# A change to a kernel

A Trainium2 kernel in Tile for eight cores. Each change is traced through the code before it is run; then its result is given, and at the end why.

## The inputs

From the reference program:

~~~python
D_MODEL = 1024
BATCH = 1
SEQ = 256
DEPTH = 2
GRID_W = 64
CTX_LEN = 256
N_MIXERS = 2
N_POOL_LAYERS = (DEPTH + 1) // 2
N_DELTA_LAYERS = DEPTH // 2
NORM_EPS = 1e-6
POOL_WINDOWS = (2, 4, 8, 16)
N_POOL_GROUPS = 4
POOL_GROUP = D_MODEL // N_POOL_GROUPS
DN_HEADS = 8
DN_HEAD_DIM = D_MODEL // DN_HEADS
DN_CONV = 5
DN_CHUNK = 64
PEER_HEADS = 8
PEER_KEY_DIM = 256
PEER_N_KEYS = 128
PEER_N_EXPERTS = PEER_N_KEYS ** 2
PEER_TOPK = 16
PEER_BLOCK = 128
kernel_name = "hybrid_pool_deltanet_peer_dit"
_drawn_inputs = setup_float32
def setup_float32(seed: int = 0) -> dict:
    key = jax.random.key(0)
    ks = jax.random.split(key, 24)
    D = D_MODEL
    f32 = jnp.float32
    nrm = lambda k, shape, s: jax.random.normal(k, shape, f32) * s
    dt = jnp.exp(jax.random.uniform(ks[13], (N_DELTA_LAYERS, 2, DN_HEADS), f32,
                                    minval=float(np.log(1e-3)), maxval=float(np.log(1e-1))))
    return {
        "x": nrm(ks[0], (BATCH, SEQ, D), 1.0),
        "c": nrm(ks[1], (BATCH, D), 1.0),
        "ctx": nrm(ks[2], (BATCH, CTX_LEN, D), 1.0),
        "c_ctx": nrm(ks[3], (D,), 1.0),
        "mod_w": nrm(ks[4], (DEPTH, D, 6 * D), 0.5 * D ** -0.5),
        "mod_b": nrm(ks[5], (DEPTH, 6 * D), 0.02),
        "norm1_g": 1.0 + nrm(ks[6], (DEPTH, D), 0.02),
        "norm2_g": 1.0 + nrm(ks[7], (DEPTH, D), 0.02),
        "pool_w": nrm(ks[8], (N_POOL_LAYERS, N_POOL_GROUPS, POOL_GROUP, POOL_GROUP), POOL_GROUP ** -0.5),
        "pool_scale": 1.0 + nrm(ks[9], (N_POOL_LAYERS, D), 0.1),
        "dn_w_in": nrm(ks[10], (N_DELTA_LAYERS, D, 4 * D + 4 * DN_HEADS), D ** -0.5),
        "dn_conv_w": nrm(ks[11], (N_DELTA_LAYERS, DN_CONV, 3 * D), DN_CONV ** -0.5),
        "dn_a_log": jnp.log(jax.random.uniform(ks[12], (N_DELTA_LAYERS, 2, DN_HEADS), f32, minval=1.0, maxval=16.0)),
        "dn_dt_bias": dt + jnp.log(-jnp.expm1(-dt)),
        "dn_norm_g": 1.0 + nrm(ks[14], (N_DELTA_LAYERS, DN_HEAD_DIM), 0.02),
        "dn_w_out": nrm(ks[15], (N_DELTA_LAYERS, D, D), D ** -0.5),
        "peer_wq": nrm(ks[16], (DEPTH, D, PEER_HEADS * PEER_KEY_DIM), D ** -0.5),
        "peer_keys": nrm(ks[17], (DEPTH, PEER_HEADS, 2, PEER_N_KEYS, PEER_KEY_DIM // 2), (PEER_KEY_DIM // 2) ** -0.5),
        "peer_u": nrm(ks[18], (DEPTH, PEER_N_EXPERTS, D), D ** -0.5),
        "peer_v": nrm(ks[19], (DEPTH, PEER_N_EXPERTS, D), 0.5),
        "final_g": 1.0 + nrm(ks[20], (D,), 0.02),
    }
def setup_float32(seed=0):
    import zlib
    import numpy as np
    out = dict(_drawn_inputs(seed))
    spreads = {}
    factors = {'ctx': 3.055,
     'c_ctx': 4.378,
     'norm1_g': 4.146,
     'norm2_g': 3.287,
     'dn_norm_g': 8.0,
     'final_g': 2.952}
    for name, (base, spread) in spreads.items():
        noise = np.random.default_rng([zlib.crc32(name.encode()), seed]).standard_normal(out[name].shape)
        drawn = base * np.exp(spread * noise) if base else spread * noise
        out[name] = __import__('jax').numpy.asarray(drawn.astype(out[name].dtype))
    for name, factor in factors.items():
        out[name] = (out[name] * factor).astype(out[name].dtype)
    return out
def setup_inputs():
    return {k: jnp.asarray(v).astype(jnp.bfloat16) for k, v in setup_float32(0).items()}
~~~

## The kernel

This version passes the check below. Parts that the changes do not touch are left out, as marked.

~~~python
import numpy as np
import ml_dtypes
import concourse.bass as bass
from concourse import mybir
BF = mybir.dt.bfloat16
F32 = mybir.dt.float32
U32 = mybir.dt.uint32
ACT = mybir.ActivationFunctionType
ALU = mybir.AluOpType
AX = mybir.AxisListType
GROUPS = [list(range(8))]
EPS = 1e-6
# ... lines 13 to 64 left out
def _bc(ap, dim, n):
    shape = list(ap.shape)
    v = ap.unsqueeze(dim)
    shape.insert(dim, n)
    return v.to_broadcast(shape)
def kernel(tc, ins, outs):
    nc = tc.nc
    out = outs[0]
    pid = nc.partition_id()
    def dbg(name, ap):
        if DBG is not None:
            DBG(name, ap)
    from contextlib import ExitStack
    es = ExitStack()
    const = es.enter_context(tc.sbuf_pool(name="const", bufs=1))
    wp = es.enter_context(tc.sbuf_pool(name="weights", bufs=1))
    pers = es.enter_context(tc.sbuf_pool(name="pers", bufs=1))
    work = es.enter_context(tc.sbuf_pool(name="work", bufs=2))
    ps = es.enter_context(tc.psum_pool(name="ps", bufs=4))
    accp = es.enter_context(tc.psum_pool(name="accp", bufs=1))
    def psum(name="ps"):
        return ps.tile([128, 512], F32, name=name, tag="ps")
    def psum_bf(name="psb"):
        return ps.tile([128, 1024], BF, name=name, tag="ps")
    cin = const.tile([16, 128], BF, name="cin")
    nc.sync.dma_start(out=cin[0:8, :], in_=ins["c"][0, :].rearrange("(k p) -> k p", p=128))
    nc.scalar.dma_start(out=cin[8:16, :], in_=ins["c_ctx"][:].rearrange("(k p) -> k p", p=128))
    cb_np = _consts_bf()
    cbd = nc.inline_tensor(cb_np, name="cbf")
# ... lines 94 to 101 stand in the diff
    nc.sync.dma_start(out=modb[:], in_=ins["mod_b"][:, :].rearrange("l (j c) -> (l j) c", c=128))
    xin = pers.tile([128, 4, 1024], BF, name="xin", tag="slP0")
    xs = pers.tile([128, 4, 1024], BF, name="xs", tag="slP1")
    xT = pers.tile([128, 8, 512], BF, name="xT", tag="slQ0")
    pT = pers.tile([128, 8, 512], BF, name="pT", tag="slQ1")
    pm = pers.tile([128, 4, 2, 2, 256], BF, name="pm", tag="slR0")
    sq = pers.tile([128, 8, 512], BF, name="sq", tag="slR1")
# ... lines 109 to 115 left out
    al = const.tile([128, 3, 16], BF, name="al")
    cf_np = _consts_f()
    cfd = nc.inline_tensor(cf_np, name="cff")
    cf = const.tile([128, cf_np.shape[1]], F32, name="cf")
    identf, trif, trib, onesf = [cf[:, i * 128:(i + 1) * 128] for i in range(4)]
    pm_np = _pool_mats()
    pmd = nc.inline_tensor(pm_np, name="poolm")
# ... lines 123 to 129 stand in the diff
        kr = work.tile([128, 2, 128], BF, name="kraw", tag="kraw")
        nc.sync.dma_start(out=kr[:], in_=ins["peer_keys"][l, 0].rearrange("p k d -> k p d"))
        kraw[l] = kr
    def keys_T(l):
        kr = kraw[l]
        kp = psum_bf("kps")
        for p in range(2):
            nc.tensor.transpose(kp[:, p * 128:(p + 1) * 128], kr[:, p, :], identb)
        keysT[l] = wp.tile([128, 2, 128], F32, name=f"keysT{l}", tag="keysT")
        nc.vector.tensor_copy(keysT[l][:], kp[:, 0:256].rearrange("d (p k) -> d p k", p=2))
    def load_u(l, es_=range(16), on_act=lambda e: e % 2 == 1):
# ... lines 141 to 148 stand in the diff
            dst = uT[l][:, :, e * 128:(e + 1) * 128]
            src = tp[:].rearrange("d (k e) -> d k e", k=8)
            if on_act(e):
                nc.scalar.copy(dst, src)
            else:
                nc.vector.tensor_copy(dst, src)
    def load_v(l):
        vt[l] = wp.tile([128, 16, 1024], BF, name=f"vt{l}", tag="vt")
        for g in range(8):
            nc.sync.dma_start(out=vt[l][:, 2 * g:2 * g + 2, :],
                              in_=ins["peer_v"][l, g * 256:(g + 1) * 256, :].rearrange("(e p) d -> p e d", p=128))
# ... lines 160 to 165 left out
    cps = psum_bf("cps")
# ... lines 167 to 176 left out
    g1 = [gcol[:, 0:8], gcol[:, 8:16]]
    g2 = [gcol[:, 16:24], gcol[:, 24:32]]
# ... lines 179 to 186 left out
    def mods(l):
        mp = psum("mps")
        for j in range(6):
            for k in range(8):
                nc.tensor.matmul(mp[:, 2 * j:2 * j + 2], modws[:, l, k, j * 128:(j + 1) * 128], sc[:, :, k], start=(k == 0), stop=(k == 7))
        if l == 0:
            gain_cols()
        mrow = const.tile([128, 6, 2], F32, name=f"mrow{l}")
        nc.vector.tensor_tensor(mrow[:], mp[:, 0:12].rearrange("p (j s) -> p j s", s=2), _bc(bcol[:, 6 * l:6 * l + 6], 2, 2), ALU.add)
        if l == 0:
            gate_bulk(mrow)
        mall = pers.tile([128, 8, 12], F32, name=f"mall{l}")
        with tc.collective(replica_groups=GROUPS, shared_outs=[mall[:]], sems=1) as cc:
            (rs,) = cc.sems
            inc = cc.remote_dma_broadcast_einops(mall[:], mrow[:].rearrange("p j s -> p (j s)"), remote_sem=rs, repeat="R p c -> S p R c")
            cc.wait_inc(rs, inc, acquire=[mall[:]])
        modsT[l] = mall[:].rearrange("p r c -> p (r c)").rearrange("p (m k s) -> p s m k", m=6, s=2)
# ... lines 204 to 206 left out
    ss = const.tile([128, 4], F32, name="ss")
    def rsqrt_ms(dst, src, n):
        nc.scalar.activation(dst, src, ACT.Sqrt, scale=1.0 / n, bias=epsc[0:dst.shape[0], :])
        nc.vector.reciprocal(dst, dst)
    def affine_cols(l, which, gains):
        a = pers.tile([128, 2, 8], F32, name=f"aff{l}{which}")
        m = modsT[l]
        nc.vector.tensor_scalar(a[:], m[:, :, which + 1, :], 1.0, None, ALU.add)
        nc.vector.tensor_tensor(a[:], a[:], _bc(gains, 1, 2), ALU.mult)
        return a, m[:, :, which, :]
# ... lines 217 to 228 stand in the diff
                nc.tensor.matmul(sbp[:, (st * 2 + p) * 128:(st * 2 + p + 1) * 128], qb[:, p, st:st + 1].to_broadcast([128, 128]),
# ... lines 230 to 236 stand in the diff
    def finish_scores(l, ntile, qps, sqs, sb, rs_bc):
        n = ntile * 128
        qT = work.tile([128, 2, 512], F32, name="qT", tag="w4")
        nc.scalar.copy(qT[:, 0, 0:n], qps[0][:, 0:n])
        nc.vector.tensor_copy(qT[:, 1, 0:n], qps[1][:, 0:n])
        ssc = accp.tile([128, 512], F32, name="ssc", tag="acc10")
# ... lines 243 to 247 left out
        S = pers.tile([128, 4, 2, 128], F32, name="S", tag="S")
# ... lines 249 to 258 left out
        rbp = accp.tile([128, 512], F32, name="rbp", tag="acc11")
        for a in range(ntile):
            nc.tensor.matmul(rbp[:, a * 128:(a + 1) * 128], rc[:, a:a + 1].to_broadcast([128, 128]), identf, start=True, stop=True)
        nc.scalar.copy(rs_bc[:, 0:n], rbp[:, 0:n])
        dbg(f"S{l}", S[:, 0:ntile])
        return S
    man = tc.manual_schedule(engines={mybir.EngineType.PE, mybir.EngineType.DVE, mybir.EngineType.Activation})
# ... lines 266 to 284 stand in the diff
    nc.vector.tensor_copy(gcol[:], gcol_ps[:, 0:48])
    def pool_mm(k):
        pp = accp.tile([128, 512], F32, name="pp", tag=f"acc{(k // 2) % 2}{k % 2}")
        for s in range(2):
            for kk in range(2):
                nc.tensor.matmul(pp[:, s * 256:(s + 1) * 256], xs[:, 2 * s + kk, k * 128:(k + 1) * 128],
                                 pm[:, k // 2, s, kk, :], start=(kk == 0), stop=(kk == 1))
# ... lines 292 to 297 stand in the diff
    def pooled(k):
        for s in range(2):
            sl = slice(s * 256, (s + 1) * 256)
            if s == 0:
                nc.scalar.mul(pT[:, k, sl], pps[k][:, sl], a1[:, s, k:k + 1])
# ... lines 303 to 307 left out
    hu = pers.tile([128, 8, 512], BF, name="hu", tag="slP0")
    qps = [psum("qp") for p in range(2)]
    def mix(o):
        yp = psum("yp")
        for kk in range(2):
            nc.tensor.matmul(yp[:], poolw[:, o // 2, kk, (o % 2) * 128:(o % 2 + 1) * 128], pT[:, 2 * (o // 2) + kk, :],
                             start=(kk == 0), stop=(kk == 1))
        for s in range(2):
            sl = slice(s * 256, (s + 1) * 256)
            nc.vector.scalar_tensor_tensor(hx[:, o, sl], yp[:, sl], gt[:, s, o:o + 1], xT[:, o, sl], ALU.mult, ALU.add)
        for s in range(2):
            sl = slice(s * 256, (s + 1) * 256)
            nc.scalar.mul(hu[:, o, sl], hx[:, o, sl], a2[:, s, o:o + 1])
        if o % 2:
            nc.gpsimd.tensor_tensor(sq[:, o, :], hx[:, o, :], hx[:, o, :], ALU.mult)
# ... lines 323 to 350 stand in the diff
    hown = pers.tile([128, 8, 4, 16], F32, name="hown")
    nc.vector.tensor_copy(hown[:].rearrange("d k a p -> d (k a) p"),
                          hx[:].rearrange("d k (a r p) -> d (k a) r p", a=4, r=8)[:, :, bass.ds(pid, 1), :].rearrange("d q o p -> d q (o p)"))
    hT = pers.tile([128, 8, 512], BF, name="hT", tag="hT")
    for o in range(8):
        eng = nc.gpsimd if o % 2 else nc.vector
        eng.tensor_tensor(hx[:, o, :], hx[:, o, :], rs_bc[:], ALU.mult)
    for o in range(8):
        nc.scalar.activation(hT[:, o, 0:256], hx[:, o, 0:256], ACT.Identity, scale=a2[:, 0, o:o + 1], bias=b2[:, 0, o:o + 1])
        if o % 2 == 0:
            nc.vector.tensor_scalar(hT[:, o, 256:512], hx[:, o, 256:512], a2[:, 1, o:o + 1], b2[:, 1, o:o + 1], ALU.mult, ALU.add)
        else:
# ... lines 363 to 375 stand in the diff
        I = pers.tile([128, ut, 2, 16], U32, name="I", tag=f"I{u}")
        If = pers.tile([128, ut, 2, 16], F32, name="If", tag=f"If{u}")
        for a in range(ut):
            for p in range(2):
                s2 = work.tile([128, 128], F32, name="s2", tag="s2")
                src = S[:, a0 + a, p, :]
# ... lines 382 to 388 left out
        C = pers.tile([128, ut, NSLOT], F32, name="C", tag=f"C{u}")
        CD = pers.tile([128, ut, NSLOT], F32, name="CD", tag=f"CD{u}")
        for t, src in ((C, V), (CD, If)):
# ... lines 392 to 413 left out
        for a in range(ut):
            for k in range(16):
                junk = work.tile([128, NSLOT], BF, name="jk", tag="jk")
                nc.vector.scalar_tensor_tensor(junk[:], iotab[:, 0:NSLOT], POf[:, a, k:k + 1], CD[:, a, :], ALU.is_equal, ALU.mult,
                                               accum_out=code[:, a, k:k + 1])
# ... lines 419 to 435 left out
        with tc.collective(replica_groups=GROUPS, shared_outs=[pkr[:]], sems=1) as cc:
            (rs,) = cc.sems
            inc = cc.remote_dma_broadcast_einops(pkr[:], pks[:], remote_sem=rs,
# ... lines 439 to 444 stand in the diff
        for h in range(n // 16):
            c = slice(h * 16, (h + 1) * 16)
            A, B = hot[h % 2]
            nc.vector.tensor_tensor(A, iota16[:], _bc(pkr[:, 0, c], 1, 128), ALU.is_equal)
            nc.vector.tensor_tensor(B, iota16[:], _bc(pkr[:, 1, c], 1, 128), ALU.is_equal)
            nc.vector.tensor_tensor(B, B, _bc(pkr[:, 2, c], 1, 128), ALU.mult)
# ... lines 451 to 456 left out
        gr = pers.tile([128, 8, 16, n], BF, name="gr", tag=f"slR{u}")
        with tc.collective(replica_groups=GROUPS, shared_outs=[gr[:]], sems=1) as cc:
            (rs,) = cc.sems
            inc = cc.remote_dma_broadcast_einops(gr[:].rearrange("e s f t -> e s (f t)"), gs[:].rearrange("e s f t -> e s (f t)"),
                                                 remote_sem=rs, rearrange="R e S c -> S e R c")
            cc.wait_inc(rs, inc, acquire=[gr[:]])
        return gr
    def experts_out(l, u, ut, act, gr):
        n = ut * 16
        for e in range(16):
            av = act[:, e, :].rearrange("e (a r p) -> e r a p", a=ut, r=8)
            gv = gr[:, :, e, :].rearrange("e r (a p) -> e r a p", p=16)
            for a in range(ut):
                nc.vector.tensor_tensor(av[:, :, a, :], av[:, :, a, :], gv[:, :, a, :], ALU.mult)
        ysr = pers.tile([128, 2, ut, 1024], BF, name="ysr", tag=f"slP{u}")
        ys, yr = ysr[:, 0], ysr[:, 1]
        ac = [[accp.tile([128, 512], F32, name=f"acc{i}{j}", tag=f"acc{i if ut == 2 else u}{j}") for j in range(2)] for i in range(ut)]
        for e in range(16):
            for a in range(ut):
                for j in range(2):
                    nc.tensor.matmul(ac[a][j][:], act[:, e, a * 128:(a + 1) * 128], vt[l][:, e, j * 512:(j + 1) * 512],
                                     start=(e == 0), stop=(e == 15))
# ... lines 479 to 484 stand in the diff
            (rs,) = cc.sems
            inc = cc.remote_dma_broadcast_einops(yr.rearrange("q a d -> q (a d)"), ys.rearrange("t a d -> t (a d)"),
                                                 remote_sem=rs, rearrange="R (S p) c -> S (R p) c")
            cc.wait_inc(rs, inc, acquire=[yr])
        yf = psum("yf")
        for k in range(8):
            for a in range(ut):
                nc.tensor.matmul(yf[:, k * n + a * 16:k * n + a * 16 + 16], yr[:, a, k * 128:(k + 1) * 128], sel, start=True, stop=True)
        return yf
    def peer(l, ut, S, hrhs, finish_unit, mid):
        T = 2 * ut * 128
# ... lines 496 to 583 stand in the diff
    for q in range(2):
# ... lines 585 to 596 stand in the diff
        v = big[:, boff[0]:boff[0] + n]
        boff[0] += n
        return v
    cT = sub(1536).rearrange("c (j t) -> c j t", j=3)
# ... lines 601 to 627 stand in the diff
    nc.vector.tensor_tensor(ab[:, :, 0, :], ab[:, :, 0, :], _bc(alh[:, 1, :], 2, 4), ALU.add)
    nc.vector.tensor_scalar(ab[:, :, 1, :], ab[:, :, 1, :], -1.0, None, ALU.mult)
    abe = pers.tile([128, 2, 2, 4], F32, name="abe")
    abf = ab[:].rearrange("t r w a -> t (r w a)")
    nc.vector.scalar_tensor_tensor(abe[:].rearrange("t r w a -> t (r w a)"), abf, -1.0, abf, ALU.mult, ALU.max)
    nc.scalar.activation(abe[:], abe[:], ACT.Exp, scale=-1.0)
    nc.scalar.activation(abe[:], abe[:], ACT.Ln, bias=onesf[:, 0:1])
    spl = pers.tile([128, 2, 2, 4], F32, name="spl")
    nc.vector.scalar_tensor_tensor(spl[:].rearrange("t r w a -> t (r w a)"), ab[:].rearrange("t r w a -> t (r w a)"), 0.0,
# ... lines 637 to 669 stand in the diff
        for a in range(4):
            nc.tensor.matmul(stp[:, j * 4 + a:j * 4 + a + 1], sqk[:, j, a * 128:(a + 1) * 128], onesb[:, 0:1], start=True, stop=True)
    for d in range(2):
        nc.tensor.matmul(stp[:, 8 + d * 4:12 + d * 4], (trif, trib)[d], g[:, d, :], start=True, stop=True)
    nc.tensor.matmul(stp[:, 16:24], onesf, g[:].rearrange("t r a -> t (r a)"), start=True, stop=True)
# ... lines 675 to 727 left out
    def fill(q):
# ... lines 729 to 740 left out
        elif q == 3:
            nc.vector.tensor_scalar(rq[:], rq[:], 128.0 ** -0.5, None, ALU.mult)
            nc.gpsimd.tensor_tensor(zs, zs, _bc(ngb[:], 1, 2), ALU.mult)
            for d in range(2):
                for a in range(4):
                    nc.scalar.mul(vb[:, d, a, :], vn[:, a, :], sx[:, 2, d, a:a + 1])
        elif q == 4:
# ... lines 748 to 755 stand in the diff
            yp = psum("yp2")
            for a in range(4):
                nc.tensor.matmul(yp[:, a * 128:(a + 1) * 128], Aof[d][:, l, a, :], Zm[:, d, a, :], start=True, stop=True)
            nc.scalar.copy(Ym[:, d], v4(yp[:]))
        for d in range(2):
            zp2 = psum("zp2")
# ... lines 762 to 781 left out
    vnew = pers.tile([128, 2, 128], BF, name="vnew")
# ... lines 783 to 786 left out
    for step in range(4):
        for d in range(2):
# ... lines 789 to 791 left out
            else:
                wsp = psum("wsp")
                nc.tensor.matmul(wsp[:, 0:128], wTm[:, d, a, :], Sb[:, d, :], start=True, stop=True)
                nc.vector.tensor_tensor(vnew[:, d, :], um[:, d, a, :], wsp[:, 0:128], ALU.subtract)
                vv = vnew[:, d, :]
            if a < 2:
# ... lines 798 to 803 stand in the diff
                if step == 0:
                    nc.vector.tensor_copy(Sb[:, d, :], snp[:, 0:128])
                    nc.scalar.copy(Sf[:, d, :], snp[:, 0:128])
                else:
# ... lines 808 to 815 stand in the diff
    for a in range(2):
        o1 = work.tile([128, 128], F32, name="o1", tag="o1")
        c = slice(a * 128, (a + 1) * 128)
        nc.scalar.mul(o1[:], qsp[0][:, c], sx[:, 3, 0, a:a + 1])
        nc.vector.scalar_tensor_tensor(o1[:], qsp[1][:, c], sx[:, 3, 1, a:a + 1], o1[:], ALU.mult, ALU.add)
        nc.vector.tensor_tensor(o1[:], o1[:], attp[a][:, 0:128], ALU.add)
# ... lines 822 to 830 left out
    with tc.collective(replica_groups=GROUPS, shared_outs=[ofull], sems=1) as cc:
        (rs,) = cc.sems
        inc = cc.remote_dma_broadcast_einops(ofull, oT[:], remote_sem=rs, repeat="R d c -> S d R c")
        cc.wait_inc(rs, inc, acquire=[ofull])
    dbg("ofull", ofull)
    load_v(1)
# ... lines 837 to 843 stand in the diff
        for k in range(8):
            nc.tensor.matmul(wop[:, 0:256], wouts[k // 4][:, k % 4, m * 128:(m + 1) * 128], ofull[:, k, :], start=(k == 0), stop=(k == 7))
        for a in range(2):
            nc.vector.scalar_tensor_tensor(hx2[:, m, a * 128:(a + 1) * 128].rearrange("d (r p) -> d r p", r=8),
                                           wop[:, a * 128:(a + 1) * 128].rearrange("d (r p) -> d r p", r=8), modsT[1][:, 0, 2, m:m + 1],
                                           hxr[:, :, m, a * 16:(a + 1) * 16], ALU.mult, ALU.add)
# ... lines 850 to 864 left out
    def finish1(a, yf):
        tf = work.tile([128, 8, 16], F32, name="tf", tag="tf")
        nc.vector.tensor_tensor(tf[:], yf[:, 0:128].rearrange("d (k t) -> d k t", k=8), _bc(modsT[1][:, 0, 5, :], 2, 16), ALU.mult)
        hv = hown2[:, :, a, :]
# ... lines 869 to 884 left out
        with tc.collective(replica_groups=GROUPS, shared_outs=[fr[:, a]], sems=1) as cc:
            (rs,) = cc.sems
            inc = cc.remote_dma_broadcast_einops(fr[:, a], fs[:], remote_sem=rs, repeat="R q c -> S q R c")
            cc.wait_inc(rs, inc, acquire=[fr[:, a]])
# ... lines 889 to 891 left out
        fr_box.append(wp.tile([16, 2, 8, 1024], BF, name="fr", tag="uT"))
# ... lines 893 to 898 left out
~~~

## The check

Each version is built for the chip and then run in the instruction-level simulator with its race detector on. The run must end, and the outputs must be finite and agree with the reference within bounds. A version can fail by a data race, a semaphore race, a deadlock, NaN or inf, wrong values, a read of memory that it has not written, or a refusal by the build. The simulator fills memory that was never written with NaN and refuses most reads of bytes that still belong to an earlier tile. Tile gives a tile its slot at its first write; tiles of one tag take their slots in the order in which the code first writes them, while other ready work may be reordered; a deadlock over slots is found when the kernel is built. The race detector takes semaphore waits and drains, with what follows from them, as order. Queue order serves between TensorE's matmuls and transposes, except in the row-tile case below; on another engine it does not order a compute instruction's write after an earlier compute instruction's read, whatever the distance. It also counts as data races, when nothing orders them, two engines on one PSUM bank and 32-partition quadrant, reads included; two matmuls from different row tiles of one tiling mode into one bank and quadrant; and two Pool instructions in which different Q7 cores both read or both write the same 16 partitions, the cores being counted from each operand's start partition. A wait on an engine's compute instruction covers its earlier compute instructions. Most reads of SBUF or PSUM bytes last written under another tensor's name are refused, padding included.

## Change 1, to the kernel above

~~~diff
--- before.py
+++ after.py
@@ -94,8 +94,8 @@
     cb = const.tile([128, 400], BF, name="cb")
     nc.scalar.dma_start(out=cb[:], in_=cbd[:, 0:400])
     identb, iotab, onesb, sel = cb[:, 0:128], cb[:, 128:256], cb[:, 256:384], cb[:, 384:400]
-    modwt = wp.tile([128, 12288], BF, name="modwt", tag="vt")
-    modws = modwt[:].rearrange("p (l k c) -> p l k c", l=2, k=8)
+    modwt = wp.tile([128, 16384], BF, name="modwt", tag="vt")
+    modws = modwt[:, 0:12288].rearrange("p (l k c) -> p l k c", l=2, k=8)
     for k in range(2):
         nc.sync.dma_start(out=modws[:, 0, 4 * k:4 * k + 4], in_=ins["mod_w"][0, 512 * k:512 * k + 512].rearrange("(k p) c -> p k c", p=128))
     modb = const.tile([12, 128], BF, name="modb")
@@ -123,7 +123,7 @@
     nc.sync.dma_start(out=pm[:], in_=pmd[:, :].rearrange("p (w s k t) -> p w s k t", w=4, s=2, k=2))
     nc.sync.dma_start(out=cf[:, 0:128], in_=cfd[:, 0:128])
     poolw = pers.tile([128, 4, 2, 256], BF, name="poolw", tag="hT")
-    wq, keysT, uT, vt, kraw = {}, {}, {}, {}, {}
+    wq, keysT, uT, vt, kraw, uraws = {}, {}, {}, {}, {}, {}
     def load_wq(l):
         wq[l] = wp.tile([128, 8, 256], BF, name=f"wq{l}", tag="wq")
         nc.sync.dma_start(out=wq[l][:], in_=ins["peer_wq"][l].rearrange("(k p) c -> p k c", p=128))
@@ -141,8 +141,11 @@
         if l not in uT:
             uT[l] = wp.tile([128, 8, 2048], BF, name=f"uT{l}", tag="uT")
         for e in es_:
-            raw = work.tile([128, 1024], BF, name="uraw", tag="uraw", bufs=3)
-            nc.sync.dma_start(out=raw[:], in_=ins["peer_u"][l, e * 128:(e + 1) * 128, :])
+            if (l, e) in uraws:
+                raw = uraws[l, e]
+            else:
+                raw = work.tile([128, 1024], BF, name="uraw", tag="uraw", bufs=3)
+                nc.sync.dma_start(out=raw[:], in_=ins["peer_u"][l, e * 128:(e + 1) * 128, :])
             tp = psum_bf("ups")
             for k in range(8):
                 nc.tensor.transpose(tp[:, k * 128:(k + 1) * 128], raw[:, k * 128:(k + 1) * 128], identb)
@@ -217,12 +220,14 @@
     def score_bias(l, b, ns):
         bb = pers.tile([128, ns, 8], BF, name=f"bb{l}")
         nc.vector.tensor_copy(bb[:], b[:, 0:ns, :])
+        yield
         qbp = psum("qbp")
         for p in range(2):
             for k in range(8):
                 nc.tensor.matmul(qbp[:, p * 2:p * 2 + ns], wq[l][:, k, p * 128:(p + 1) * 128], bb[:, :, k], start=(k == 0), stop=(k == 7))
         qb = pers.tile([128, 2, 2], F32, name=f"qb{l}")
         nc.vector.tensor_copy(qb[:, :, 0:ns], qbp[:, 0:4].rearrange("d (p s) -> d p s", p=2)[:, :, 0:ns])
+        yield
         sbp = psum("sbp")
         for st in range(ns):
             for p in range(2):
@@ -230,7 +235,7 @@
                                  keysT[l][:, p, :], start=True, stop=True)
         sb = pers.tile([128, 2, 256], F32, name=f"sb{l}", tag="sb")
         nc.vector.tensor_copy(sb[:, 0:ns, :], sbp[:, 0:ns * 256].rearrange("t (s c) -> t s c", s=ns))
-        return sb
+        yield sb
     def q_step(l, qps, hu_k, k):
         for p in range(2):
             nc.tensor.matmul(qps[p][:, 0:hu_k.shape[-1]], wq[l][:, k, p * 128:(p + 1) * 128], hu_k, start=(k == 0), stop=(k == 7))
@@ -266,19 +271,19 @@
     man.__enter__()
     mods(0)
     rstd0 = const.tile([128, 4], F32, name="rstd0")
-    for a in range(4):
+    for a in (0, 2):
         nc.scalar.activation(xs[:, a, :], xin[:, a, :], ACT.Square, accum_out=ss[:, a:a + 1])
+        nc.vector.scalar_tensor_tensor(xs[:, a + 1, :], xin[:, a + 1, :], 1.0, xin[:, a + 1, :], ALU.mult, ALU.mult,
+                                       accum_out=ss[:, a + 1:a + 2])
     def x_transpose(k):
         tp = psum_bf("xtp")
         for a in range(4):
             nc.tensor.transpose(tp[:, a * 128:(a + 1) * 128], xin[:, a, k * 128:(k + 1) * 128], identb)
         nc.vector.tensor_copy(xT[:, k, :], tp[:, 0:512])
-    for k in range(5):
-        x_transpose(k)
     rsqrt_ms(rstd0[:], ss[:], 1024)
     for a in range(4):
         nc.vector.tensor_scalar(xs[:, a, :], xin[:, a, :], rstd0[:, a:a + 1], None, ALU.mult)
-    for k in range(5, 8):
+    for k in range(4):
         x_transpose(k)
     gcol_ps = psum_bf("gps")
     nc.tensor.transpose(gcol_ps[:, 0:48], grow[:], identb[0:48, 0:48])
@@ -292,6 +297,11 @@
         return pp
     pps = [pool_mm(k) for k in range(4)]
     load_wq(0)
+    uextra = pers.tile([128, 2, 1024], BF, name="uextra", tag="S")
+    for e in range(6):
+        raw = modwt[:, 12288 + e * 1024:13312 + e * 1024] if e < 4 else uextra[:, e - 4]
+        nc.sync.dma_start(out=raw, in_=ins["peer_u"][0, e * 128:(e + 1) * 128, :])
+        uraws[0, e] = raw
     a1, _ = affine_cols(0, 0, g1[0])
     gt = pers.tile([128, 2, 8], F32, name="gt")
     nc.vector.tensor_tensor(gt[:], modsT[0][:, :, 2, :], _bc(pscale, 1, 2), ALU.mult)
@@ -323,28 +333,37 @@
         else:
             nc.scalar.activation(sq[:, o, :], hx[:, o, :], ACT.Square)
     a2, b2 = affine_cols(0, 3, g2[0])
+    sbg = score_bias(0, b2, 2)
+    next(sbg)
     pooled(0)
     pooled(1)
     mix(0)
     pooled(2)
     pooled(3)
     mix(1)
+    for k in range(4, 8):
+        x_transpose(k)
     pooled(4)
     pooled(5)
     mix(2)
     pooled(6)
     pooled(7)
+    mix(3)
     keys_T(0)
-    load_u(0, (0,), lambda e: False)
-    for o in range(3, 8):
+    q_step(0, qps, hu[:, 0, :], 0)
+    load_u(0, (0, 1), lambda e: e % 2 == 0)
+    for o in range(4, 8):
         mix(o)
         q_step(0, qps, hu[:, o - 3, :], o - 3)
-        load_u(0, (2 * o - 5, 2 * o - 4) if o < 7 else (), lambda e: e % 2 == 0)
+        if o == 4:
+            next(sbg)
+        elif o == 5:
+            sb0 = next(sbg)
+        load_u(0, ((2, 3), (4, 5), (6, 7), (8,))[o - 4], lambda e: e % 2 == 0)
     nc.vector.tensor_copy(modws[:, 1, 0, 0:1], hx[:, 7, 0:1])
     nc.sync.dma_start(out=modws[:, 1], in_=ins["mod_w"][1].rearrange("(k p) c -> p k c", p=128))
     for o in range(5, 8):
         q_step(0, qps, hu[:, o, :], o)
-    sb0 = score_bias(0, b2, 2)
     dbg("hx", hx[:])
     rs_bc = pers.tile([128, 512], F32, name="rs_bc")
     S0 = finish_scores(0, 4, qps, lambda k: sq[:, k, :], sb0, rs_bc)
@@ -363,13 +382,6 @@
             nc.scalar.activation(hT[:, o, 256:512], hx[:, o, 256:512], ACT.Identity, scale=a2[:, 1, o:o + 1], bias=b2[:, 1, o:o + 1])
     dbg("hT", hT[:])
     man.__exit__(None, None, None)
-    nc.sync.dma_start(out=al[:, 0, :], in_=ins["dn_a_log"][:, :, :].rearrange("o d h -> o (d h)").to_broadcast([128, 16]))
-    nc.sync.dma_start(out=al[:, 1, :], in_=ins["dn_dt_bias"][:, :, :].rearrange("o d h -> o (d h)").to_broadcast([128, 16]))
-    alh = const.tile([128, 2, 2], F32, name="alh")
-    nc.vector.tensor_copy(alh[:], al[:, 0:2, :].rearrange("p x (d h) -> p (x d) h", h=8)[:, :, bass.ds(pid, 1)].rearrange("p (x d) o -> p x (d o)", x=2))
-    nea = const.tile([128, 2], F32, name="nea")
-    nc.scalar.activation(nea[:], alh[:, 0, :], ACT.Exp)
-    nc.vector.tensor_scalar(nea[:], nea[:], -1.0, None, ALU.mult)
     def route(l, u, ut, S):
         a0 = u * ut
         V = pers.tile([128, ut, 2, 16], F32, name="V", tag=f"V{u}")
@@ -439,6 +451,10 @@
                                                  rearrange="R (x k) S c -> S (R k) x c", sizes={"x": 3})
             cc.wait_inc(rs, inc, acquire=[pkr[:]])
         return pkr
+    def warm_sqrt(src):
+        w = work.tile([128, 1], F32, name="warm", tag="warm")
+        nc.vector.tensor_scalar(w[:], src, 0.0, 1.0, ALU.mult, ALU.add)
+        nc.scalar.activation(w[:], w[:], ACT.Sqrt)
     def gate_matrix(l, u, ut, pkr, hot):
         n = ut * 16
         gs = pers.tile([128, 8, 16, n], BF, name="gs", tag=f"slP{u}")
@@ -479,6 +495,8 @@
         for a in range(ut):
             nc.vector.tensor_copy(ys[:, a, 0:512], ac[a][0][:])
             nc.scalar.copy(ys[:, a, 512:1024], ac[a][1][:])
+        if u == (1, 0)[l]:
+            warm_sqrt(ys[:, 0, 0:1])
         if l == 0 and u == 1:
             load_u(1, range(0, 4))
         with tc.collective(replica_groups=GROUPS, shared_outs=[yr], sems=1) as cc:
@@ -496,88 +514,139 @@
         act = [pers.tile([128, 16, ut * 128], BF, name=f"act{u}", tag=f"slQ{u}") for u in range(2)]
         def experts_in(es_):
             for e in es_:
-                if l == 0 and e + 3 < 16 and e + 3 >= 9:
-                    load_u(0, (e + 3,), lambda e: True)
+                if e + 3 < 16 and e + 3 >= 9:
+                    load_u(l, (e + 3,), lambda e: True)
                 up = psum("up")
                 for k in range(8):
                     nc.tensor.matmul(up[:, 0:T], uT[l][:, k, e * 128:(e + 1) * 128], hrhs(k), start=(k == 0), stop=(k == 7))
                 for u in range(2):
                     nc.scalar.activation(act[u][:, e, :], up[:, u * ut * 128:(u + 1) * ut * 128], ACT.Gelu)
         pkr = []
+        cuts = ((0, 8), (8, 15)) if l == 0 else ((0, 9), (9, 16))
         for u in range(2):
-            experts_in(range(6 * u, 6 * u + 6))
+            experts_in(range(*cuts[u]))
             pkr.append(route(l, u, ut, S))
-        experts_in(range(12, 16))
+        experts_in(range(cuts[1][1], 16))
         hots = pers.tile([128, 4, 128, 16], BF, name="hots", tag="slX")
         hot = [(hots[:, 2 * q], hots[:, 2 * q + 1]) for q in range(2)]
         gr = [gate_matrix(l, u, ut, pkr[u], hot if ut == 2 else hot[u:u + 1]) for u in range(2)]
         mid()
-        for u in range(2):
-            finish_unit(u, experts_out(l, u, ut, act[u], gr[u]))
+        if l == 0:
+            for u in range(2):
+                finish_unit(u, experts_out(l, u, ut, act[u], gr[u]))
+        else:
+            yfs = [experts_out(l, u, ut, act[u], gr[u]) for u in range(2)]
+            for u in range(2):
+                finish_unit(u, yfs[u])
+    mods(1)
+    load_v(0)
+    load_wq(1)
+    nc.sync.dma_start(out=cf[:, 128:512], in_=cfd[:, 128:512])
+    nc.sync.dma_start(out=al[:, 0, :], in_=ins["dn_a_log"][:, :, :].rearrange("o d h -> o (d h)").to_broadcast([128, 16]))
+    nc.sync.dma_start(out=al[:, 1, :], in_=ins["dn_dt_bias"][:, :, :].rearrange("o d h -> o (d h)").to_broadcast([128, 16]))
+    alh = const.tile([128, 2, 2], F32, name="alh")
+    nc.vector.tensor_copy(alh[:], al[:, 0:2, :].rearrange("p x (d h) -> p (x d) h", h=8)[:, :, bass.ds(pid, 1)].rearrange("p (x d) o -> p x (d o)", x=2))
+    nea = const.tile([128, 2], F32, name="nea")
+    nc.scalar.activation(nea[:], alh[:, 0, :], ACT.Exp)
+    nc.vector.tensor_scalar(nea[:], nea[:], -1.0, None, ALU.mult)
+    a11, b11 = affine_cols(1, 0, g1[1])
+    a12, b12 = affine_cols(1, 3, g2[1])
+    W = {}
+    def dn_load():
+        slRa = pers.tile([128, 4096], BF, name="slRa", tag="slR0")
+        slRb = pers.tile([128, 4096], BF, name="slRb", tag="slR1")
+        W["slRa"] = slRa
+        W["W4"] = slRa[:].rearrange("d (k j c) -> d k j c", k=8, j=4)
+        W["upad"] = slRb[:, 0:1560].rearrange("c (j s t) -> c j s t", j=3, s=2)
+        W["dgm"] = slRb[:, 1560:3480].rearrange("c (q m) -> c q m", q=15)
+        W["wab"] = slRb[:, 3480:3736].rearrange("d (k q) -> d k q", k=8)
+        cbm = pers.tile([128, 2048], BF, name="cbm", tag="S")
+        nc.sync.dma_start(out=cbm[:], in_=cbd[:, 400:2448])
+        W["lmask"] = [[cbm[:, (d * 7 + l) * 128:(d * 7 + l + 1) * 128] for l in range(7)] for d in range(2)]
+        W["amask"] = [cbm[:, 1792 + d * 128:1920 + d * 128] for d in range(2)]
+        for j in (1, 0, 2, 3):
+            nc.sync.dma_start(out=W["W4"][:, :, j, :],
+                              in_=ins["dn_w_in"][0][:, bass.ds(pid * 128 + j * 1024, 128)].rearrange("(k p) c -> p k c", p=128))
+        nc.sync.dma_start(out=W["wab"], in_=ins["dn_w_in"][0][:, 4096:4128].rearrange("(k p) c -> p k c", p=128))
+        cw = const.tile([15, 128], BF, name="cw")
+        for j in range(3):
+            nc.sync.dma_start(out=cw[j * 5:(j + 1) * 5, :], in_=ins["dn_conv_w"][0][:, bass.ds(pid * 128 + j * 1024, 128)])
+        nc.vector.memset(slRb[:, 0:1560], 0.0)
+        cwp = psum_bf("cwp")
+        nc.tensor.transpose(cwp[:, 0:15], cw[:], identb[0:15, 0:15])
+        cwc = const.tile([128, 15], F32, name="cwc")
+        nc.vector.tensor_copy(cwc[:], cwp[:, 0:15])
+        for q in range(15):
+            nc.gpsimd.tensor_scalar(W["dgm"][:, q, :], identb, cwc[:, q:q + 1], None, ALU.mult)
+        W["hT1"] = pers.tile([128, 2, 8, 8, 32], BF, name="hT1", tag="hT")
     def finish0(u, yf):
+        if u == 0:
+            dn_load()
         tmpo = work.tile([128, 8, 32], F32, name="tmpo", tag="w4")
         nc.vector.tensor_tensor(tmpo[:], yf[:, 0:256].rearrange("d (k t) -> d k t", k=8), _bc(modsT[0][:, u, 5, :], 2, 32), ALU.mult)
         hv = hown[:, :, 2 * u:2 * u + 2, :].rearrange("d k a p -> d k (a p)")
         nc.vector.tensor_tensor(hv, hv, tmpo[:], ALU.add)
-    mods(1)
-    load_v(0)
-    load_wq(1)
-    a11, b11 = affine_cols(1, 0, g1[1])
-    a12, b12 = affine_cols(1, 3, g2[1])
+        sqo = work.tile([128, 8, 32], BF, name="sqo", tag="sqo")
+        nc.scalar.activation(sqo[:], hv, ACT.Square)
+        sp1 = psum("sp1")
+        for k in range(8):
+            nc.tensor.matmul(sp1[:, 0:32], onesb, sqo[:, k, :], start=(k == 0), stop=(k == 7))
+        rs1 = pers.tile([128, 32], F32, name=f"rs1{u}")
+        rsqrt_ms(rs1[:], sp1[:, 0:32], 1024)
+        hn = pers.tile([128, 8, 32], BF, name=f"hn{u}")
+        t1 = work.tile([128, 8, 32], F32, name="hnt", tag="w4")
+        nc.vector.tensor_tensor(t1[:], hv, _bc(a11[:, u, :], 2, 32), ALU.mult)
+        nc.vector.tensor_tensor(t1[:], t1[:], _bc(rs1[:], 1, 8), ALU.mult)
+        nc.vector.tensor_tensor(hn[:], t1[:], _bc(b11[:, u, :], 2, 32), ALU.add)
+        dst = W["hT1"][:, u]
+        with tc.collective(replica_groups=GROUPS, shared_outs=[dst], sems=1) as cc:
+            (rs,) = cc.sems
+            inc = cc.remote_dma_broadcast_einops(dst.rearrange("d r k c -> d r (k c)"), hn[:].rearrange("d k c -> d (k c)"),
+                                                 remote_sem=rs, repeat="R d c -> S d R c")
+            cc.wait_inc(rs, inc, acquire=[dst])
+        if u == 0:
+            slX = pers.tile([128, 2, 2048], F32, name="slXb", tag="slX")
+            W["slX"] = slX
+            hxs = pers.tile([128, 8, 32], F32, name="hxs")
+            nc.vector.tensor_copy(hxs[:], hv)
+            with tc.collective(replica_groups=GROUPS, shared_outs=[slX[:, 0, :]], sems=1) as cc:
+                (rs,) = cc.sems
+                inc = cc.remote_dma_broadcast_einops(slX[:, 0, :].rearrange("d (r c) -> d r c", r=8), hxs[:].rearrange("d k c -> d (k c)"),
+                                                     remote_sem=rs, repeat="R d c -> S d R c")
+                cc.wait_inc(rs, inc, acquire=[slX[:, 0, :]])
+        project(u)
+        if u == 1:
+            keys_T(1)
+            load_u(1, range(4, 6))
+    def project(u):
+        def h1(k):
+            return W["hT1"][:, u, :, k, :].rearrange("d r (a p) -> d a r p", a=2)
+        def perm(t):
+            return t.rearrange("c (a r p) -> c a r p", a=2, r=8)
+        abq = psum("abq")
+        for k in range(8):
+            nc.tensor.matmul(perm(abq[0:32, 0:256]), W["wab"][:, k, :], h1(k), start=(k == 0), stop=(k == 7))
+        abr = work.tile([32, 256], F32, name=f"abr{u}", tag="abr")
+        nc.vector.tensor_copy(abr[:], abq[0:32, 0:256])
+        W["abr", u] = abr
+        for js in ((1, 0), (2, 3)[:2 - u]):
+            pj = psum("pj")
+            for x, j in enumerate(js):
+                for k in range(8):
+                    nc.tensor.matmul(perm(pj[:, x * 256:(x + 1) * 256]), W["W4"][:, k, j, :], h1(k), start=(k == 0), stop=(k == 7))
+            for x, j in enumerate(js):
+                sl = pj[:, x * 256:(x + 1) * 256]
+                if j == 3:
+                    zt = pers.tile([128, 256], F32, name="zt", tag="rs_bc")
+                    nc.vector.tensor_copy(zt[:], sl)
+                    W["zt"] = zt
+                elif j == 0:
+                    nc.vector.tensor_copy(W["upad"][:, j, u, 2:258], sl)
+                else:
+                    nc.scalar.copy(W["upad"][:, j, u, 2:258], sl)
     peer(0, 2, S0, lambda k: hT[:, k, :], finish0, lambda: None)
-    nc.sync.dma_start(out=cf[:, 128:512], in_=cfd[:, 128:512])
-    dbg("hown", hown[:])
-    sqo = work.tile([128, 8, 64], BF, name="sqo", tag="w4")
-    nc.scalar.activation(sqo[:], hown[:].rearrange("d k a p -> d k (a p)"), ACT.Square)
-    sp1 = psum("sp1")
-    for k in range(8):
-        nc.tensor.matmul(sp1[:, 0:64], onesb, sqo[:, k, :], start=(k == 0), stop=(k == 7))
-    rs1 = pers.tile([128, 64], F32, name="rs1")
-    rsqrt_ms(rs1[:], sp1[:, 0:64], 1024)
-    hn = pers.tile([128, 8, 64], BF, name="hn")
-    t1 = work.tile([128, 8, 64], F32, name="hnt", tag="w4")
-    nc.vector.tensor_tensor(t1[:], hown[:].rearrange("d k a p -> d k (a p)"), _bc(rs1[:], 1, 8), ALU.mult)
-    t1v = t1[:].rearrange("d k (s t) -> d k s t", s=2)
-    nc.vector.tensor_tensor(t1v, t1v, _bc(a11[:].rearrange("d s k -> d k s"), 3, 32), ALU.mult)
-    nc.vector.tensor_tensor(hn[:].rearrange("d k (s t) -> d k s t", s=2), t1v, _bc(b11.rearrange("d s k -> d k s"), 3, 32), ALU.add)
-    keys_T(1)
-    load_u(1, range(4, 12))
-    hT1 = pers.tile([128, 8, 8, 64], BF, name="hT1", tag="hT")
-    with tc.collective(replica_groups=GROUPS, shared_outs=[hT1[:]], sems=1) as cc:
-        (rs,) = cc.sems
-        inc = cc.remote_dma_broadcast_einops(hT1[:].rearrange("d r k c -> d r (k c)"), hn[:].rearrange("d k c -> d (k c)"),
-                                             remote_sem=rs, repeat="R d c -> S d R c")
-        cc.wait_inc(rs, inc, acquire=[hT1[:]])
-    slX = pers.tile([128, 2, 2048], F32, name="slXb", tag="slX")
-    hxs = pers.tile([128, 8, 32], F32, name="hxs")
-    nc.vector.tensor_copy(hxs[:], hown[:, :, 0:2, :].rearrange("d k a p -> d k (a p)"))
+    slX, slRa, lmask, amask = W["slX"], W["slRa"], W["lmask"], W["amask"]
     hxr = slX[:, 0, :].rearrange("d (r k c) -> d r k c", r=8, k=8)
-    with tc.collective(replica_groups=GROUPS, shared_outs=[slX[:, 0, :]], sems=1) as cc:
-        (rs,) = cc.sems
-        inc = cc.remote_dma_broadcast_einops(slX[:, 0, :].rearrange("d (r c) -> d r c", r=8), hxs[:].rearrange("d k c -> d (k c)"),
-                                             remote_sem=rs, repeat="R d c -> S d R c")
-        cc.wait_inc(rs, inc, acquire=[slX[:, 0, :]])
-    dbg("hT1", hT1[:])
-    def h1(k):
-        return hT1[:, :, k, :].rearrange("d r (a p) -> d a r p", a=4)
-    def h1a(k, a):
-        return hT1[:, :, k, a * 16:(a + 1) * 16]
-    slRa = pers.tile([128, 4096], BF, name="slRa", tag="slR0")
-    slRb = pers.tile([128, 4096], BF, name="slRb", tag="slR1")
-    W4 = slRa[:].rearrange("d (k j c) -> d k j c", k=8, j=4)
-    upad = slRb[:, 0:1560].rearrange("c (j s t) -> c j s t", j=3, s=2)
-    dgm = slRb[:, 1560:3480].rearrange("c (q m) -> c q m", q=15)
-    wab = slRb[:, 3480:3736].rearrange("d (k q) -> d k q", k=8)
-    cbm = pers.tile([128, 2048], BF, name="cbm", tag="S")
-    nc.sync.dma_start(out=cbm[:], in_=cbd[:, 400:2448])
-    lmask = [[cbm[:, (d * 7 + l) * 128:(d * 7 + l + 1) * 128] for l in range(7)] for d in range(2)]
-    amask = [cbm[:, 1792 + d * 128:1920 + d * 128] for d in range(2)]
-    for j in range(4):
-        nc.sync.dma_start(out=W4[:, :, j, :], in_=ins["dn_w_in"][0][:, bass.ds(pid * 128 + j * 1024, 128)].rearrange("(k p) c -> p k c", p=128))
-    nc.sync.dma_start(out=wab, in_=ins["dn_w_in"][0][:, 4096:4128].rearrange("(k p) c -> p k c", p=128))
-    cw = const.tile([15, 128], BF, name="cw")
-    for j in range(3):
-        nc.sync.dma_start(out=cw[j * 5:(j + 1) * 5, :], in_=ins["dn_conv_w"][0][:, bass.ds(pid * 128 + j * 1024, 128)])
     ngb = const.tile([128, 128], BF, name="ngb")
     nc.sync.dma_start(out=ngb[:], in_=ins["dn_norm_g"][:, :].to_broadcast([128, 128]))
     wouts = []
@@ -585,12 +654,6 @@
         w_ = pers.tile([128, 4, 1024], BF, name=f"wout{q}", tag=f"slP{q}")
         nc.sync.dma_start(out=w_[:], in_=ins["dn_w_out"][0, q * 512:(q + 1) * 512].rearrange("(k p) c -> p k c", p=128))
         wouts.append(w_)
-    cwp = psum_bf("cwp")
-    nc.tensor.transpose(cwp[:, 0:15], cw[:], identb[0:15, 0:15])
-    cwc = const.tile([128, 15], F32, name="cwc")
-    nc.vector.tensor_copy(cwc[:], cwp[:, 0:15])
-    for q in range(15):
-        nc.vector.tensor_scalar(dgm[:, q, :], identb, cwc[:, q:q + 1], None, ALU.mult)
     big = wp.tile([128, 16384], BF, name="dnbig", tag="vt")
     boff = [0]
     def sub(n):
@@ -601,27 +664,13 @@
     sqk = sub(1024).rearrange("c (j t) -> c j t", j=2)
     kn = sub(512).rearrange("t (a d) -> t a d", a=4)
     vn = sub(512).rearrange("t (a d) -> t a d", a=4)
-    kg = sub(1024).rearrange("t (r a d) -> t r a d", r=2, a=4)
-    kbg = sub(1024).rearrange("t (r a d) -> t r a d", r=2, a=4)
-    vb = sub(1024).rearrange("t (r a d) -> t r a d", r=2, a=4)
-    Bm = sub(1024).rearrange("t (r a d) -> t r a d", r=2, a=4)
-    Zm = sub(1024).rearrange("t (r a d) -> t r a d", r=2, a=4)
-    Tm = sub(1024).rearrange("t (r a d) -> t r a d", r=2, a=4)
-    Ym = sub(1024).rearrange("t (r a d) -> t r a d", r=2, a=4)
-    um = sub(1024).rearrange("t (r a d) -> t r a d", r=2, a=4)
-    wTm = sub(1024).rearrange("t (r a d) -> t r a d", r=2, a=4)
+    kg, kbg, vb, Bm, Zm, Tm, Ym, um, wTm = [sub(1024).rearrange("t (r a d) -> t r a d", r=2, a=4) for _ in range(9)]
     atn = sub(512).rearrange("t (r a d) -> t r a d", r=2, a=2)
     zs = sub(256).rearrange("t (a d) -> t a d", a=2)
     Aof = [pers.tile([128, 7, 4, 128], BF, name=f"Aof{d}", tag=f"slQ{d}") for d in range(2)]
-    nc.vector.memset(slRb[:, 0:1560], 0.0)
-    abq = psum("abq")
-    for k in range(8):
-        nc.tensor.matmul(abq[0:32, :].rearrange("c (a r p) -> c a r p", a=4, r=8), wab[:, k, :], h1(k), start=(k == 0), stop=(k == 7))
-    abr = work.tile([32, 512], F32, name="abr", tag="w4")
-    nc.scalar.copy(abr[:], abq[0:32, :])
     abp = psum("abp")
     for a in range(4):
-        nc.tensor.transpose(abp[:, a * 32:(a + 1) * 32], abr[:, a * 128:(a + 1) * 128], identf[0:32, 0:32])
+        nc.tensor.transpose(abp[:, a * 32:(a + 1) * 32], W["abr", a // 2][:, (a % 2) * 128:(a % 2 + 1) * 128], identf[0:32, 0:32])
     ab = pers.tile([128, 2, 2, 4], F32, name="ab")
     nc.vector.tensor_copy(ab[:].rearrange("t r w a -> t a (r w)"),
                           abp[:, 0:128].rearrange("t (a q h) -> t (a q) h", a=4, q=4)[:, :, bass.ds(pid, 1)].rearrange("t (a q) o -> t a (q o)", a=4))
@@ -637,33 +686,20 @@
                                    abe[:].rearrange("t r w a -> t (r w a)"), ALU.max, ALU.add)
     g = pers.tile([128, 2, 4], F32, name="g")
     nc.vector.tensor_tensor(g[:], spl[:, :, 0, :], _bc(nea[:], 2, 4), ALU.mult)
-    pjs = {}
-    for j, tag in ((1, "acc00"), (0, "acc01"), (2, "acc10")):
-        pjs[j] = accp.tile([128, 512], F32, name="pj", tag=tag)
-        for k in range(8):
-            nc.tensor.matmul(pjs[j][:].rearrange("c (a r p) -> c a r p", a=4, r=8), W4[:, k, j, :], h1(k), start=(k == 0), stop=(k == 7))
-        if j == 0:
-            nc.vector.tensor_copy(upad[:, j, :, 2:258], pjs[j][:].rearrange("c (s t) -> c s t", s=2))
-        else:
-            nc.scalar.copy(upad[:, j, :, 2:258], pjs[j][:].rearrange("c (s t) -> c s t", s=2))
-    zq = accp.tile([128, 512], F32, name="zq", tag="acc11")
-    for k in range(8):
-        nc.tensor.matmul(zq[:, 0:256].rearrange("c (a r p) -> c a r p", a=2, r=8), W4[:, k, 3, :], h1(k)[:, 0:2], start=(k == 0), stop=(k == 7))
-    zt = work.tile([128, 256], F32, name="zt", tag="w4")
-    nc.vector.tensor_copy(zt[:], zq[:, 0:256])
-    for j in (1, 0, 2):
-        cp = psum("cp")
-        for s in range(2):
+    for s in range(2):
+        cps = {}
+        for j in (1, 0, 2):
+            if j != 0:
+                cpt = psum("cp")
+            cp = cpt[:, 0:256] if j != 0 else cpt[:, 256:512]
             for tap in range(5):
-                nc.tensor.matmul(cp[:, s * 256:(s + 1) * 256], dgm[:, j * 5 + tap, :], upad[:, j, s, tap:tap + 256],
-                                 start=(tap == 0), stop=(tap == 4))
-        nc.scalar.activation(cT[:, j, :], cp[:], ACT.Silu)
-        if j < 2:
-            nc.vector.tensor_tensor(sqk[:, j, :], cT[:, j, :], cT[:, j, :], ALU.mult)
+                nc.tensor.matmul(cp, W["dgm"][:, j * 5 + tap, :], W["upad"][:, j, s, tap:tap + 256], start=(tap == 0), stop=(tap == 4))
+            nc.scalar.activation(cT[:, j, s * 256:(s + 1) * 256], cp, ACT.Silu)
+        nc.vector.tensor_tensor(sqk[:, :, s * 256:(s + 1) * 256], cT[:, 0:2, s * 256:(s + 1) * 256], cT[:, 0:2, s * 256:(s + 1) * 256], ALU.mult)
     qT, kT = cT[:, 0, :], cT[:, 1, :]
     zp = psum("zp")
     for a in range(2):
-        nc.tensor.transpose(zp[:, a * 128:(a + 1) * 128], zt[:, a * 128:(a + 1) * 128], identf)
+        nc.tensor.transpose(zp[:, a * 128:(a + 1) * 128], W["zt"][:, a * 128:(a + 1) * 128], identf)
     nc.scalar.activation(zs, zp[:, 0:256].rearrange("t (a d) -> t a d", a=2), ACT.Silu)
     stp = psum("stp")
     for j in range(2):
@@ -748,8 +784,6 @@
             for d in range(2):
                 for a in range(4):
                     nc.scalar.mul(kbg[:, d, a, :], kn[:, a, :], sx[:, 1, d, a:a + 1])
-        elif q == 5:
-            load_u(1, range(12, 16), lambda e: True)
     v4 = lambda t: t.rearrange("j (a i) -> j a i", a=4)
     for l in range(1, 7):
         for d in range(2):
@@ -798,6 +832,9 @@
                 nc.tensor.matmul(qsp[d][:, a * 128:(a + 1) * 128], qT[:, a * 128:(a + 1) * 128], Sb[:, d, :], start=True, stop=True)
                 nc.tensor.matmul(attp[a][:, 0:128], atn[:, d, a, :], vv, start=(done[a] == 0), stop=(done[a] == 1))
                 done[a] += 1
+            if step == 1 and d == 1:
+                warm_sqrt(vnew[:, 1, 0:1])
+                load_u(1, range(6, 9), lambda e: True)
             if step < 3:
                 snp = psum("snp")
                 nc.tensor.matmul(snp[:, 0:128], kg[:, d, a, :], vv, start=True, stop=True)
@@ -808,8 +845,6 @@
                     gl = sx[:, 4, d, a:a + 1]
                     nc.vector.scalar_tensor_tensor(Sb[:, d, :], Sf[:, d, :], gl, snp[:, 0:128], ALU.mult, ALU.add)
                     nc.vector.scalar_tensor_tensor(Sf[:, d, :], Sf[:, d, :], gl, snp[:, 0:128], ALU.mult, ALU.add)
-    warm = work.tile([128, 1], F32, name="warm", tag="warm")
-    nc.scalar.activation(warm[:], onesf[:, 0:1], ACT.Sqrt)
     oT = pers.tile([128, 256], BF, name="oT")
     otp = psum_bf("otp")
     oss = pers.tile([128, 2], F32, name="oss")
@@ -837,7 +872,7 @@
     hx2 = slX[:, 1, :].rearrange("d (k t) -> d k t", k=8)
     sq2 = slRa[:, 0:2048].rearrange("d (k t) -> d k t", k=8)
     hu2 = slRa[:, 2048:4096].rearrange("d (k t) -> d k t", k=8)
-    sb1 = score_bias(1, b12, 1)
+    sb1 = list(score_bias(1, b12, 1))[-1]
     qps = [accp.tile([128, 512], F32, name="qp1", tag=f"acc0{p}") for p in range(2)]
     for m in range(8):
         wop = psum("wop")
~~~

### Trace

1. Inventory of the diff.
 - `modwt` grows to 16384 BF columns (tag "vt"); `modws` views the first 12288.
 - `uraws` dict; `load_u` takes a preloaded raw where one exists.
 - `score_bias` becomes a generator with three yields.
 - Squares are split between ACT and DVE; `x_transpose` 0..3 stays early.
 - `uextra` (tag "S") and six peer_u DMAs are added.
 - `x_transpose(4..7)` moves behind `mix(1)`; the mix/q_step/load_u order changes.
 - The `al`/`alh`/`nea` block moves later.
 - `warm_sqrt` is new; experts cuts and `yfs` change.
 - `dn_load`, per-unit `finish0` and `project` replace the joint block (tags slR0, slR1, S, hT, slX, rs_bc).
 - The convolution runs per half `s`, the groups of j=1 and j=0 in one bank.
 - `load_u(1, ...)` is split again; `warm` is replaced.

2. Preloaded raws. For e=0..3 the slice is `modwt[:, 12288 + e * 1024:13312 + e * 1024]`; e=3 ends at 16384, inside the tile. e=4,5 use `uextra[:, 0..1]`, 1024 columns each. The names match, and the DMA writes precede `load_u(0, (0, 1), ...)`. `uextra` is last read at e=5 (o=5), before S is written in `finish_scores`. The "vt" size already has a 16384-column tile in `dnbig`, so nothing grows. Closed.

3. Coverage of uT. l=0: (0,1), then (2,3),(4,5),(6,7),(8,), then e+3=9..15 from `experts_in` e=6..12. Expert e=9 needs column block 9, loaded at e=6. l=1: 0..3, 4..5, 6..8, then 9..15. All 16 are present in both layers.

4. `score_bias` as generator. The first `next(sbg)` copies b2; at o=4 the second does qbp; at o=5 the third yields `sb`. wq[0] and keysT[0] exist by then (`keys_T(0)` stands ahead of the loop). For layer 1, `list(...)[-1]` is the tile. Closed.

5. q_step coverage and `start=(k == 0)`. k=0 is issued before the loop, o=4..7 give k=1..4, and the last loop gives 5..7. All eight occur once, in order.

6. Squares. DVE `scalar_tensor_tensor` computes (x*1)*x with accum_out into `ss[:, a + 1:a + 2]`, for a+1=1,3; ACT fills 0 and 2. Each column is written before `rsqrt_ms`. Both operands start at partition 0. Closed.

7. Slot life of xin against hu. `xin = pers.tile(... tag="slP0")` and `hu = pers.tile(... tag="slP0")`, in a pool with bufs=1. hu is first written by `nc.scalar.mul(hu[:, o, sl], ...)` in `mix(0)`. `x_transpose(4..7)` reads xin (`xin[:, a, k * 128:(k + 1) * 128]`) and now stands after `mix(1)`. So hu[0] on ACT must wait until the PE transposes for k=7 have read xin. Question: can PE get there while ACT stands still?

8. The region lies between `man.__enter__()` and `man.__exit__`, whose engines are PE, DVE and Activation, so those three keep code order. ACT order: pooled(0) s=0, pooled(1) s=0, hu[0], sq[0], pooled(2) s=0, pooled(3) s=0, hu[1]. With hu[0] blocked, pooled(2) and pooled(3) on ACT are blocked too.
 DVE order: hx[0], pooled(2)/(3) other half (by the shape of the branch), hx[1], then the xT copies. hx[0] and hx[1] need yp, gt and xT 0,1, none of them from the blocked ACT work.

9. PE order to the transposes. yp of `mix(0)` and of `mix(1)` use `pT[:, 2 * (o // 2) + kk, :]`, that is pT 0 and 1 for both, so they do not wait for pooled(2). The ps tag has 4 buffers; qps is not yet written, and yp and tp are drained by DVE. Left alone, these would run through. The remaining PE work is the pool matmuls.

10. Pool matmuls. `pps = [pool_mm(k) for k in range(4)]` fills tags acc00, acc01, acc10, acc11. pooled(4..7) reads `pps[4..7]`, so someone calls `pool_mm(4..7)`. The call list between pooled(0) and pooled(7) is printed and has no such call; `mix` is printed and has none. It must be inside `pooled`, whose tail (lines 303 to 307) is left out. pps[4] must exist before pooled(4), so the tail issues it by the end of pooled(3); the call that fits is `pool_mm(k + 4)` at the end of pooled(k) for k<4.

11. With that placement: pool_mm(4) and (5), at pooled(0),(1), reuse acc00 and acc01, whose reads on ACT precede hu[0]; they run. pool_mm(6) has tag acc{(6//2)%2}{0} = acc10, held by pps[2]. Its release needs `nc.scalar.mul(pT[:, 2, ...], pps[2]...)`, which sits on ACT behind hu[0]. On PE pool_mm(6) stands ahead of `mix(1)` and ahead of the transposes.
 The circle: hu[0] (ACT) waits for xin release; xin release waits for x_transpose(7) (PE); PE stands at pool_mm(6), waiting for acc10; acc10 waits for pooled(2) on ACT, behind hu[0]. Before the change all eight transposes came ahead of mix(0), so the circle had no first link. An append pattern that delays pool_mm(6) past pooled(3) would avoid it; the printed lines do not exclude that.

12. Slots outside the manual region. `dn_load` in finish0(0) writes slRb (slR1) while gr[1], also slR1, is read by the later `experts_out` of unit 1. Those reads are DVE multiplies needing only act and gr, no ps slot, and other ready work may be reordered there; slRb simply waits. hT1 (tag hT) follows the last experts_in; slXb (slX) follows both gate matrices; cbm (S) follows both routes; zt fits in rs_bc.

13. Convolution bank. j=1 fills `cpt[:, 0:256]` and j=0 fills `cpt[:, 256:512]`. By the Trainium skill's PSUM page a `first_mm` clears the whole bank's bits, not data; the j=1 group has finished its five taps, so nothing is lost. Tile serializes the ACT read against the PE write within one tensor. `pj` has the same form and closes the same way.

14. Pool and warm lines. `nc.gpsimd.tensor_scalar(W["dgm"]...)` reads identb and cwc, both SBUF, which is legal for that engine. `warm_sqrt` multiplies a written finite value by 0 and adds 1, so Sqrt(1). upad borders come from the memset and the middle 2:258 from `project`, both halves. project(1) takes j=1,0,2, since (2,3)[:1] is (2,).

15. Weighing: arithmetic, coverage and legality close. The one open circle is xin/hu on slP0 together with acc10 in the manually ordered region. It holds on every schedule if the hidden tail of `pooled` issues the matmul four steps ahead, and it would appear while the kernel is built. The forecast is a deadlock.

Verdict before the run: it deadlocks (chance of passing: 27 in 100).

### Result

The version deadlocked.

~~~text
concourse.bass_interp.DeadlockException: Deadlock detected!
Tile pp_335 (needed by I-336, InstMatmult from kernel.py::295) is waiting for a slot of tag 'acc10' of pool 'accp' (bufs=1); all of that tag's slots are held by pp_276.
Tile hu_303 (needed by I-330, InstActivation from kernel.py::330) is waiting for a slot of tag 'slP0' of pool 'pers' (bufs=1); all of that tag's slots are held by xin_129.
Tile vt0_726 (needed by I-727, InstDMACopy from kernel.py::161) is waiting for a slot of tag 'vt' of pool 'weights' (bufs=1); all of that tag's slots are held by modwt_124.
Tile wq1_735 (needed by I-736, InstDMACopy from kernel.py::129) is waiting for a slot of tag 'wq' of pool 'weights' (bufs=1); all of that tag's slots are held by wq0_286.
Tile uraw_821 (needed by I-822, InstDMACopy from kernel.py::148) is waiting for a slot of tag 'uraw' (without tag= or offset=, a tile's tag is its name) of pool 'work' (bufs=3); all of that tag's slots are held by uraw_527, uraw_539, uraw_561.
If the tiles on a line above must be live at the same time, raise bufs= for their tag or give some of them another tag.
Core 0, ins I-331, InstActivation from kernel.py::330 deadlocked waiting for instruction I-330, InstActivation from kernel.py::330 to start in instruction I-331
Core 0, ins I-332, InstActivation from kernel.py::334 deadlocked waiting for instruction I-331, InstActivation from kernel.py::330 to start in instruction I-332
Core 0, ins I-333, InstActivation from kernel.py::312 deadlocked waiting for instruction I-332, InstActivation from kernel.py::334 to start in instruction I-333
Core 0, ins I-334, InstTensorScalarPtr from kernel.py::314 deadlocked waiting for instruction I-333, InstActivation from kernel.py::312 to complete in instruction I-334
Core 0, ins I-337, InstMatmult from kernel.py::295 deadlocked waiting for instruction I-336, InstMatmult from kernel.py::295 to start in instruction I-337
[cut]
~~~

## Trying a fix

Step 11 found it: hu_303 waits for xin_129 on slP0, pp_335 for pp_276 on acc10; I-333 (line 312) queues behind hu. The message is cut. The repair can place every xin read before hu's first write; between pooled(1) and mix(0) still defers the four transposes.

~~~diff
--- before.py
+++ after.py
@@ -338,10 +338,10 @@
     pooled(0)
     pooled(1)
+    for k in range(4, 8):
+        x_transpose(k)
     mix(0)
     pooled(2)
     pooled(3)
     mix(1)
-    for k in range(4, 8):
-        x_transpose(k)
     pooled(4)
     pooled(5)
~~~

The transposes now precede mix(0) on PE, and DVE drains their tiles through the four ps slots, so xin frees slP0 without any later ACT work. ACT can then write hu and reach pooled(2), which frees acc10. qps still takes its ps slots after mix(3). The remaining risk is a second fault hidden behind this deadlock, most likely in the rebuilt dn_load, finish0 and project part, whose slot waits close on paper. Chance of passing: 80 in 100.

The patched version passed the check.

The patched version passed, so no second fault lay behind the deadlock; it was not run on a chip. The patch cures the fault: the four transposes still stand later than in the kernel before the change, and only their place behind `mix(1)` is given up. Directly after `pps = [pool_mm(k) for k in range(4)]` the printed order would also put them ahead of the first write of `hu`.

## Why change 1 failed

By the check's text a tile gets its slot at its first write. When the tag has a single slot, as `slP0` has here in a pool with `bufs=1`, that write needs the last use of the tag's earlier tile to be over, and the message shows `hu_303` waiting so for `xin_129`. Under `manual_schedule` a listed engine held at such a write holds all its later work in the region. Before the change all eight transposes stood ahead of `mix(0)`, so the last read of `xin` needed nothing that Activation does after the first write of `hu`.

On a chip. The build stops while the instructions are being ordered, so no program exists and nothing reaches a chip.

The trace in hindsight. The forecast was right, and steps 7 to 11 decided it.

Step 9 is false where it says that the transposes, left alone, would run through, and step 8 prepares the error by looking only at the inputs of hx[1]. The message has I-334, the other half of `pooled(2)`, waiting for I-333 on Activation to complete, so DVE stops there as well. hx[1] and the xT copies stand behind it on DVE. The yp of `mix(1)` and three tp tiles would then hold all four ps buffers, and `x_transpose(7)` would find none. For the same reason the remark in step 11 that a later `pool_mm(6)` would avoid the deadlock is false.

Steps 10 and 11 rested on a guess about left-out lines, that the tail of `pooled` issues `pool_mm(k + 4)`. The message supports a matmul for acc10 ahead of the transposes. The call itself is not printed, but the numbers I-333, I-334, `pp_335`, I-336 likely put it right behind the two reads in `pooled(2)`. The 'vt', 'wq' and 'uraw' lines were not foreseen and are likely followers; the patched version, which leaves those tags alone, passed.

To carry over. When a read of a tile is moved later inside a manually scheduled region, check whether it now follows the first write of another tile of the same single-slot tag, and whether anything that must happen before that read is over waits, directly or through other engines, over a slot, data or a PSUM bank, for the engine held at that write.
